# A change to a kernel

A Trainium2 kernel in raw Bass. Each change is traced through the code before it is run; then its result is given, and at the end why.

## The inputs

From the reference program:

~~~python
D_MODEL = 1024
BATCH = 1
SEQ = 256
DEPTH = 2
DEC_BATCH = 8
DEC_SEQ = 1
PAST_LEN = 2048
PAGE_SIZE = 128
MIX_DIM = 2 * D_MODEL
RWKV_DIM = MIX_DIM // 2
RWKV_HEAD = 64
RWKV_HEADS = RWKV_DIM // RWKV_HEAD
DECAY_LORA = 64
AAA_LORA = 64
GATE_LORA = 160
RWKV_PROJ = 3 * RWKV_DIM + DECAY_LORA + AAA_LORA + GATE_LORA
RWKV_GN_EPS = 64e-5
SC_DIM = MIX_DIM // 4
SC_WIDTH = 3
SC_PROJ = 3 * SC_DIM
SSM_DIM = MIX_DIM // 4
SSM_HEADDIM = 64
SSM_HEADS = SSM_DIM // SSM_HEADDIM
SSM_GROUPS = 2
SSM_STATE = 128
SSM_CONV = 4
SSM_CONV_DIM = SSM_DIM + 2 * SSM_GROUPS * SSM_STATE
SSM_PROJ = SSM_DIM + SSM_CONV_DIM + SSM_HEADS
SSD_CHUNK = 128
IN_COLS = RWKV_PROJ + SC_PROJ + SSM_PROJ
D_FF = 2816
NORM_EPS = 1e-6
kernel_name = 'hymba_rwkv7_shortconv_mamba2_macaron_step'
~~~

The reference program's inputs, by name, type and shape:

~~~text
x_prompt: float32 [1, 256, 1024]
x_sample: float32 [8, 1, 1024]
state_rwkv_shift: float32 [2, 8, 3360]
state_rwkv_wkv: float32 [2, 8, 16, 64, 64]
state_sc_buf: float32 [2, 8, 2, 512]
state_ssm_conv: float32 [2, 8, 3, 1024]
state_ssm: float32 [2, 8, 8, 64, 128]
norm_ffn1: float32 [2, 1024]
ffn1_w_in: float32 [2, 1024, 5632]
ffn1_w_out: float32 [2, 2816, 1024]
norm_mix: float32 [2, 1024]
w_in: float32 [2, 1024, 6440]
rwkv_mu: float32 [2, 3360]
rwkv_w0: float32 [2, 1024]
rwkv_w2: float32 [2, 64, 1024]
rwkv_a0: float32 [2, 1024]
rwkv_a2: float32 [2, 64, 1024]
rwkv_g2: float32 [2, 160, 1024]
rwkv_k_k: float32 [2, 1024]
rwkv_k_a: float32 [2, 1024]
rwkv_r_k: float32 [2, 16, 64]
rwkv_ln_w: float32 [2, 1024]
rwkv_ln_b: float32 [2, 1024]
sc_conv_w: float32 [2, 3, 512]
sc_norm: float32 [2, 512]
ssm_conv_w: float32 [2, 4, 1024]
ssm_conv_b: float32 [2, 1024]
ssm_dt_bias: float32 [2, 8]
ssm_A_log: float32 [2, 8]
ssm_D: float32 [2, 8]
ssm_norm: float32 [2, 512]
w_out: float32 [2, 2048, 1024]
norm_ffn2: float32 [2, 1024]
ffn2_w_in: float32 [2, 1024, 5632]
ffn2_w_out: float32 [2, 2816, 1024]
norm_final: float32 [1024]
~~~

## The kernel

This version passes the check below. Parts that the changes do not touch are left out, as marked.

~~~python
from contextlib import ExitStack
import numpy as np
import concourse.bass as bass
from concourse import mybir
F32 = mybir.dt.float32
F32R = mybir.dt.float32r
ALU = mybir.AluOpType
ACT = mybir.ActivationFunctionType
AX = mybir.AxisListType
P = 128
D = 1024
T = 256
NS = 8
N = T + NS
DEPTH = 2
KT = D // P
FF = 2816
FT = FF // P
HS = 64
RT = 8
# ... lines 21 to 28 left out
C = 64
NCH = T // C
# ... lines 31 to 37 left out
ROWS_B = (("sc_conv_w", 12), ("sc_norm", 4), ("ssm_conv_w", 32), ("ssm_conv_b", 8), ("ssm_norm", 4))
COL = {}
# ... lines 40 to 45 left out
def shape_constants():
    i = np.arange(P)
    same = (i[:, None] // C) == (i[None, :] // C)
    parts = {}
    parts["ident"] = np.eye(P)
# ... lines 51 to 61 stand in the diff
                                   np.where(i[None, :] >= i[:, None], 0.0, -1e30)], 1)
    one = np.zeros((P, 8, P))
    pair = np.zeros((P, 4, P))
    for h in range(8):
        one[h, h] = 1.0
        pair[h, h // 2, (h % 2) * HS:(h % 2 + 1) * HS] = 1.0
    parts["row8"] = one.reshape(P, -1)
    parts["pair8"] = pair.reshape(P, -1)
    parts["scan"] = np.tile((np.arange(C + 1) > 0) * 1.0, NCH)[None, :].repeat(P, 0)
    at, where = 0, {}
# ... lines 72 to 75 left out
CONST_WHERE = shape_constants()[1]
class Stage:
    def __init__(self, nc, tag):
        self.nc, self.tag, self.ctx, self.sems, self.named = nc, tag, ExitStack(), [], {}
    def __enter__(self):
        return self
    def sem(self, name):
        s = self.ctx.enter_context(self.nc.semaphore(f"{self.tag}_{name}"))
        self.sems.append(s)
        return s
    def s(self, name):
        if name not in self.named:
            self.named[name] = self.sem(name)
        return self.named[name]
    def sb(self, name, shape, dt=F32):
        return self.ctx.enter_context(self.nc.sbuf_tensor(f"{self.tag}_{name}", shape, dt))
# ... lines 92 to 99 left out
class Stream:
# ... lines 101 to 123 left out
        for (k, c0, w), src in self.pieces[p]:
# ... lines 125 to 143 left out
    def product(self, pe, n, out, x_hi, x_lo, start=True, stop=True):
        _, _, w, k = self.halves[n]
        pe.wait_ge(self.hi_ready, n + 1)
        pe.wait_ge(self.lo_ready[n % 2], n // 2 + 1)
        s = n % self.RING
        for j in range(k):
            pe.matmul(out, self.hi[:, s, j, 0:w], x_hi[:, j], start=start and j == 0, stop=False)
            pe.matmul(out, self.hi[:, s, j, 0:w], x_lo[:, j], start=False, stop=False)
            mm = pe.matmul(out, self.lo[:, s, j, 0:w], x_hi[:, j], start=False, stop=stop and j == k - 1)
        mm.then_inc(self.used, 1)
class Env:
    def const(self, name):
        at, n = CONST_WHERE[name]
        return self.cst[:, at:at + n]
# ... lines 158 to 198 left out
def ffn_stage(nc, env, layer, tag, gain, w_in, w_out):
    with Stage(nc, tag) as st:
        KP = FT // 2
# ... lines 202 to 214 left out
        ws = Stream(st, KP, pieces, halves)
# ... lines 216 to 222 left out
        IN = 2 * FT
        OUT = len(halves)
        with nc.Block() as block:
# ... lines 226 to 258 left out
            def _(dve):
# ... lines 260 to 281 left out
                for mt in range(KT):
                    c, off = mt // 2, mt % 2
# ... lines 284 to 291 left out
            def _(pe):
# ... lines 293 to 301 left out
                for n in range(IN, OUT):
                    c, kh, off = (n - IN) // 4, (n - IN) // 2 % 2, n % 2
                    mt = 2 * c + off
# ... lines 305 to 308 left out
def load_stage(nc, env, d):
    with Stage(nc, "load") as st:
        xp = st.sb("x_rows", [P, 2, D])
        xs = st.sb("x_sample_rows", [NS, D])
# ... lines 313 to 338 left out
def vector_stage(nc, env, layer, d):
    with Stage(nc, "vec") as st:
# ... lines 341 to 344 left out
        zeroed, landed = st.sem("rows_zeroed"), st.sem("rows_landed")
# ... lines 346 to 348 left out
        for which, group in ((0, ROWS_A), (1, ROWS_B)):
            for name, n in group:
                src = d[name][layer]
                at = COL[name] - which * P
                if name in ("rwkv_r_k", "sc_conv_w", "ssm_conv_w"):
                    src = src.rearrange("a b -> (a b)")
# ... lines 355 to 364 left out
        ps = env.ps
        nb = sum(n for _, n in ROWS_B)
# ... lines 367 to 420 left out
        ps = env.ps
# ... lines 422 to 484 left out
        ws = Stream(st, KT, pieces, halves)
# ... lines 486 to 489 left out
        zeroed, prev_in, act_read = st.sem("zeroed"), st.sem("prev_in"), st.sem("act_read")
        last_in, shifted, mu_done = st.sem("last_in"), st.sem("shifted"), st.sem("shift_mu_done")
        H = len(halves)
        ps = env.ps
# ... lines 494 to 576 left out
def short_mixers_stage(nc, env, mix, layer, d):
    with Stage(nc, "ssm") as st:
        s, ps = st.s, env.ps
        ident, ones, mean = env.const("ident"), env.const("ones"), env.const("mean")
# ... lines 581 to 587 left out
        one_row, cum = st.sb("one_row", [8, T]), st.sb("cum", [8, T])
        das = st.sb("dt_sample", [8, 2 * NS])
        tok = st.sb("tok_cum_dt", [P, 4, 8])
# ... lines 591 to 605 left out
        with nc.Block() as block:
# ... lines 607 to 628 left out
            def _(pool):
# ... lines 630 to 633 left out
                for m in range(4):
                    dec = spread[:, m, 0:NS].unsqueeze(2).to_broadcast([P, NS, P])
                    pool.tensor_tensor(hst[:, m], hst[:, m], dec, ALU.mult).then_inc(s("hst_decayed"), 1)
            @block.scalar
            def _(act):
# ... lines 639 to 665 left out
                for g in range(2):
                    act.wait_ge(s("ssm_ms"), g + 1)
                    act.wait_ge(s("sc_inv"), 1)
                    act.activation(root[:, g], ps[:, 4 + g, 0:N], ACT.Sqrt, bias=env.eps[:, 0:1],
                                   scale=D / 256).then_inc(s("ssm_root"), 1)
# ... lines 671 to 694 left out
                dve.tensor_copy(tok[:], ps[:, 4, 0:32].rearrange("p (a h) -> p a h", a=4)).then_inc(s("tok_in"), 1)
# ... lines 696 to 818 left out
            def _(pe):
# ... lines 820 to 898 left out
                for q in range(7):
                    if q >= 4:
                        pe.wait_ge(s("shift_rows_done"), q - 3)
                    for i in range(4 * q, min(4 * q + 4, XT)):
                        mm = pe.transpose(ps[0:9, 4 + q % 4, (i % 4) * P:(i % 4 + 1) * P], mix.last[:, i], ident)
                    mm.then_inc(s("shift_ps"), 1)
# ... lines 905 to 913 stand in the diff
        x_added = st.sem("x_added")
        with nc.Block() as block:
            @block.sync
            def _(sp):
                for p in range(len(pieces)):
                    ws.load(sp, p)
            @block.gpsimd
            def _(pool):
                for n in range(0, len(halves), 2):
                    ws.split_lo(pool, n)
            @block.scalar
# ... lines 925 to 933 stand in the diff
                        ws.split_lo(dve, n + 1)
                        ws.split_lo(dve, n + 3)
                    dve.wait_ge(ws.used, n + 1)
                    dve.tensor_tensor(env.x[:, mt], env.ps[:, mt % 4, 0:N], env.x[:, mt], ALU.add).then_inc(x_added, 1)
# ... lines 938 to 949 stand in the diff
    mix = Mix()
    def make(ctx, name, shape, dt=F32):
        return ctx.enter_context(nc.sbuf_tensor(name, shape, dt))
    with ExitStack() as ctx:
        mix.xs = make(ctx, "xs", [P, XT, N])
        mix.last = make(ctx, "last_rows", [P, XT, 9])
        mix.ys_hi = make(ctx, "y_short_hi", [P, MT - RT, N], F32R)
        mix.ys_lo = make(ctx, "y_short_lo", [P, MT - RT, N], F32R)
        with ExitStack() as short:
            mix.sc = make(short, "sc_proj", [P, 12, N])
            mix.z = make(short, "z", [P, 4, N])
            mix.xbc = make(short, "xbc", [P, 8, 3 + N])
# ... lines 962 to 969 stand in the diff
    with ExitStack() as ctx:
        def make(name, shape, dt=F32):
            return ctx.enter_context(nc.sbuf_tensor(name, shape, dt))
        mix.kkn = make("kk_normed", [P, RT, N])
        mix.nb = make("minus_b", [P, RT, N])
        mix.cum = make("cum_decay", [P, RT, NCH, C + 1])
        mix.sws = make("decay_gate_sample", [P, RT, NS])
        mix.g = make("gate", [P, RT, N])
        mix.bonus = make("bonus", [P, RT, N])
# ... lines 979 to 981 left out
def rwkv_prepare(nc, env, mix, layer, d):
    with Stage(nc, "rprep") as st:
        s, ps = st.s, env.ps
# ... lines 985 to 992 left out
        with nc.Block() as block:
# ... lines 994 to 1000 left out
            def _(pool):
                pool.memset(gates[:, :, :, 0:1], 0.0).then_inc(s("gates_zero"), 1)
                pool.memset(lnb[:], 0.5 * float(np.log(LN_SCALE))).then_inc(s("ln_bias"), 1)
            @block.scalar
            def _(act):
                act.activation(mix.xs[0:64, 24], mix.xs[0:64, 24], ACT.Tanh).then_inc(s("lr_done"), 1)
                act.activation(mix.xs[:, 25], mix.xs[:, 25], ACT.Sigmoid).then_inc(s("lr_done"), 1)
                act.activation(mix.xs[0:32, 26], mix.xs[0:32, 26], ACT.Sigmoid).then_inc(s("lr_done"), 1)
                act.wait_ge(s("gates_zero"), 1)
                for p in range(RT):
                    w_ps, a_ps, g_ps = (ps[:, 2 * i + p % 2, 0:N] for i in range(3))
# ... lines 1012 to 1028 left out
            def _(pe):
                pe.wait_ge(s("lora_in"), 64)
                pe.wait_ge(s("lr_done"), 3)
                for p in range(RT):
                    w_ps, a_ps, g_ps = (ps[:, 2 * i + p % 2, 0:N] for i in range(3))
# ... lines 1034 to 1052 left out
            def _(dve):
# ... lines 1054 to 1059 left out
                for p in range(RT):
                    dve.tensor_tensor_scan(mix.cum[:, p].rearrange("p c t -> p (c t)"), env.const("scan"),
                                           gates[:, p].rearrange("p c t -> p (c t)"), 0.0, ALU.mult,
                                           ALU.add).then_inc(s("cum_done"), 1)
                dve.wait_ge(s("lora_read"), 3 * RT)
                for p in range(RT):
                    if p >= 2:
                        dve.wait_ge(s("k_done"), p - 1)
                    dve.tensor_scalar(fac[:, p % 2], mix.nb[:, p], env.col("rwkv_k_a", p), env.oka[:, p:p + 1],
                                      ALU.mult, ALU.add).then_inc(s("fac_done"), 1)
# ... lines 1070 to 1085 left out
                dve.tensor_tensor(mix.kkn[:], mix.kkn[:], nrm[:], ALU.mult).then_inc(s("kkn_done"), 1)
                dve.wait_ge(s("kkn_done"), 1)
                dve.scalar_tensor_tensor(out=mix.nb[:], in0=mix.kkn[:], scalar=-1.0, in1=mix.nb[:], op0=ALU.mult,
                                         op1=ALU.mult).then_inc(s("nb_done"), 1)
def rwkv_pairs(nc, env, mix, layer, d):
    LV = len(LEVELS)
    with Stage(nc, "pair") as st:
        s, ps = st.s, env.ps
# ... lines 1094 to 1113 stand in the diff
                sp.wait_ge(s("fin_in"), 2 * RT)
                sp.dma_start(d["p_wkv"][layer, 0].rearrange("(m h) i j -> (h i) m j", h=2), fin[:]).then_inc(s("stored"), 16)
                sp.wait_ge(s("stored"), 16)
            @block.gpsimd
            def _(pool):
                def weigh(p):
                    b3 = p % 3
                    pool.wait_ge(s("pq_done"), 2 * p + 2)
                    if p >= 3:
                        pool.wait_ge(s("y_ps"), p - 2)
                    c4 = lambda a: a.rearrange("p (c t) -> p c t", c=NCH)
                    dec, inv = pq[:, b3, 0], pq[:, b3, 1, :, 1:C + 1]
                    for out, x0, x1 in ((ar[:, b3, 0], mix.kkn[:, p, 0:T], dec[:, :, 0:C]),
                                        (bk[:, b3, 0], mix.nb[:, p, 0:T], inv),
# ... lines 1128 to 1151 stand in the diff
                    if p >= 3:
                        act.wait_ge(s("st_in"), 8 * (p - 2))
# ... lines 1154 to 1361 stand in the diff
        state = st.sb("sample_wkv", [P, RT, NS, HS])
        eye = st.sb("eye64", [P, HS])
        diag = st.sb("diag", [P, 2, NS, HS])
        prod, outer = st.sb("prod", [P, NS, HS]), st.sb("outer", [P, NS, HS])
        sav = st.sb("sample_sa", [P, RT, NS])
        wdec = st.sb("sample_decay", [P, RT, NS])
        dev, sq = st.sb("deviation", [P, RT, N]), st.sb("dev_sq", [P, RT, N])
        y, k, v = mix.xs[:, 0:8], mix.xs[:, 8:16], mix.xs[:, 16:24]
        ident, head = env.const("ident"), env.const("head")
# ... lines 1371 to 1373 left out
        with nc.Block() as block:
# ... lines 1375 to 1383 left out
            def _(act):
                act.activation(wdec[:], mix.sws[:], ACT.Exp, scale=-DECAY).then_inc(s("wdec_done"), 1)
                act.wait_ge(s("dev_done"), RT)
                act.activation(sq[:], dev[:], ACT.Square).then_inc(s("dev_sq"), 1)
                for m in range(RT):
                    act.wait_ge(s("var_ps"), m + 1)
# ... lines 1390 to 1398 stand in the diff
                    pe.wait_ge(s("diag_done"), n + 1)
                    if n >= 4:
                        pe.wait_ge(s("row_used"), n - 3)
                    pe.matmul(ps[:, n % 4, :], head, diag[:, n % 2].rearrange("p b j -> p (b j)"), start=True,
# ... lines 1403 to 1415 left out
            def _(dve):
                dve.tensor_tensor(eye[:], ident[:, 0:HS], ident[:, HS:P], ALU.add).then_inc(s("eye"), 1)
                dve.wait_ge(s("eye"), 1)
                dve.wait_ge(s("wdec_done"), 1)
                n = [0]
                def row_diag(vec):
# ... lines 1422 to 1424 left out
                    dve.tensor_tensor(diag[:, i % 2], eye[:].unsqueeze(1).to_broadcast([P, NS, HS]),
                                      vec.unsqueeze(2).to_broadcast([P, NS, HS]), ALU.mult).then_inc(s("diag_done"), 1)
# ... lines 1427 to 1434 left out
                for m in range(RT):
# ... lines 1436 to 1459 left out
                    dve.tensor_tensor(stt, stt, outer[:], ALU.add).then_inc(s("state_new"), 1)
# ... lines 1461 to 1466 left out
                for m in range(RT):
                    dve.wait_ge(s("mean_ps"), m + 1)
                    dve.scalar_tensor_tensor(out=dev[:, m], in0=ps[:, 4 + m % 4, 0:N], scalar=-1.0 / HS, in1=y[:, m],
                                             op0=ALU.mult, op1=ALU.add).then_inc(s("dev_done"), 1)
                dve.wait_ge(s("rstd"), 1)
                dve.tensor_tensor(dev[:], dev[:], sq[:], ALU.mult).then_inc(s("normed"), 1)
                dve.wait_ge(s("normed"), 1)
                for m in range(RT):
                    dve.tensor_scalar(dev[:, m], dev[:, m], env.col("rwkv_ln_w", m), env.col("rwkv_ln_b", m), ALU.mult,
                                      ALU.add).then_inc(s("affine"), 1)
# ... lines 1477 to 1486 stand in the diff
    "p_conv": (DEPTH, 1, 3, D), "p_ssm": (DEPTH, 1, 8, HS, P),
    "s_shift": (DEPTH, NS, RWKV_PROJ), "s_wkv": (DEPTH, NS, 16, HS, HS), "s_sc": (DEPTH, NS, 2, SC),
    "s_conv": (DEPTH, NS, 3, D), "s_ssm": (DEPTH, NS, 8, HS, P),
}
def trunk(nc, d, stages=("ffn1", "mix", "ffn2")):
    with ExitStack() as ctx:
        def sb(name, shape, dt=F32):
            return ctx.enter_context(nc.sbuf_tensor(name, shape, dt))
        env = Env()
        env.cst = sb("cst", [P, sum(n for _, n in CONST_WHERE.values())])
        env.x = sb("x", [P, KT, N])
        env.eps = sb("eps", [P, 3])
        env.cols = sb("cols", [P, NCOLS])
        env.omu = sb("one_minus_mu", [P, XT])
        env.oka = sb("one_minus_ka", [P, RT])
        env.shift = sb("shift_state", [P, XT, NS])
        env.scb = sb("sc_state", [P, ST, 2 * NS])
        env.conv = sb("conv_state", [P, 8, 3 * NS])
        env.heads = sb("ssm_heads", [8, 5])
        env.dcol = sb("ssm_d", [P, 4])
        env.ps = ctx.enter_context(nc.psum_tensor("ps", [P, 8, 512], F32))
# ... lines 1508 to 1534 left out
~~~

## The check

Each version is built for the chip and then run in the instruction-level simulator with its race detector on. The run must end, and the outputs must be finite and agree with the reference within bounds. A version can fail by a data race, a semaphore race, a deadlock, NaN or inf, wrong values, a read of memory that it has not written, or a refusal by the build. The simulator fills memory that was never written with NaN and refuses most reads of bytes that still belong to an earlier tile. The race detector takes semaphore waits and drains, with what follows from them, as order. Queue order serves between TensorE's matmuls and transposes, except in the row-tile case below; on another engine it does not order a compute instruction's write after an earlier compute instruction's read, whatever the distance. It also counts as data races, when nothing orders them, two engines on one PSUM bank and 32-partition quadrant, reads included; two matmuls from different row tiles of one tiling mode into one bank and quadrant; and two Pool instructions in which different Q7 cores both read or both write the same 16 partitions, the cores being counted from each operand's start partition. A wait on an engine's compute instruction covers its earlier compute instructions. Most reads of SBUF or PSUM bytes last written under another tensor's name are refused, padding included.

## Change 1, to the kernel above

~~~diff
--- before.py
+++ after.py
@@ -51,11 +51,12 @@
     parts["mean"] = np.full((P, P), 1.0 / D)
     parts["ones"] = np.ones((P, P))
     parts["head"] = same * 1.0
-    parts["cau"] = np.concatenate([same & (i[:, None] < i[None, :]), same & (i[:, None] <= i[None, :])], 1) * 1.0
-    parts["low"] = (same & (i[:, None] > i[None, :])) * 1.0
+    parts["cau2"] = np.concatenate([same & (i[:, None] < i[None, :]), same & (i[:, None] <= i[None, :])], 1) * 1.0
+    parts["eye64"] = np.concatenate([np.eye(C), np.eye(C)], 0)
     def level(b):
         return ((i[:, None] // (2 * b)) == (i[None, :] // (2 * b))) & (i[:, None] % (2 * b) >= b) & (i[None, :] % (2 * b) < b)
     parts["first"] = np.concatenate([level(1), level(1).T], 1) * 1.0
+    parts["first_compact"] = np.concatenate([level(1)[0:C, 0:C]] * 2, 0) * 1.0
     parts["levels"] = np.concatenate([level(b).T for b in LEVELS], 1) * 1.0
     t = np.arange(T)
     parts["neg"] = np.concatenate([np.where(t[None, :] >= i[:, None], 0.0, -1e30),
@@ -905,9 +906,12 @@
 def output_stage(nc, env, mix, layer, d):
     with Stage(nc, "out") as st:
         w = d["w_out"][layer].rearrange("(k p) c -> p k c", p=P)
+        yr_hi = st.sb("y_rwkv_hi", [P, RT, N], F32R)
+        yr_lo = st.sb("y_rwkv_lo", [P, RT, N], F32R)
+        y_hi_done, y_lo_done = st.sem("y_hi_done"), st.sem("y_lo_done")
         pieces, halves = [], []
         for c in range(KT // 2):
-            for kh in range(2):
+            for kh in (1, 0):
                 halves += [(len(pieces), off * P, P, KT) for off in range(2)]
                 pieces.append([((KT, 0, 2 * P), w[:, kh * KT:(kh + 1) * KT, c * 2 * P:(c + 1) * 2 * P])])
         ws = Stream(st, KT, pieces, halves)
@@ -925,9 +929,15 @@
             def _(act):
                 for n in range(len(halves)):
                     ws.split_hi(act, n)
+                    if n < 4:
+                        act.activation(yr_hi[:, 2 * n:2 * n + 2], mix.xs[:, 2 * n:2 * n + 2], ACT.Copy).then_inc(y_hi_done, 1)
             @block.vector
             def _(dve):
                 ws.split_lo(dve, 1)
+                for n in range(4):
+                    dve.wait_ge(y_hi_done, n + 1)
+                    dve.tensor_tensor(yr_lo[:, 2 * n:2 * n + 2], mix.xs[:, 2 * n:2 * n + 2],
+                                      yr_hi[:, 2 * n:2 * n + 2].bitcast(F32), ALU.subtract).then_inc(y_lo_done, 1)
                 for mt in range(KT):
                     n = 4 * (mt // 2) + 2 + mt % 2
                     if mt % 2 == 0:
@@ -938,12 +948,15 @@
             @block.tensor
             def _(pe):
                 for n in range(len(halves)):
-                    c, kh, off = n // 4, n // 2 % 2, n % 2
+                    c, second, off = n // 4, n // 2 % 2, n % 2
                     mt = 2 * c + off
-                    if mt >= 4 and kh == 0:
+                    if mt >= 4 and not second:
                         pe.wait_ge(x_added, mt - 3)
-                    ws.product(pe, n, env.ps[:, mt % 4, 0:N], (mix.yr_hi, mix.ys_hi)[kh], (mix.yr_lo, mix.ys_lo)[kh],
-                               start=kh == 0, stop=kh == 1)
+                    if n == 2:
+                        pe.wait_ge(y_hi_done, 4)
+                        pe.wait_ge(y_lo_done, 4)
+                    ws.product(pe, n, env.ps[:, mt % 4, 0:N], (mix.ys_hi, yr_hi)[second], (mix.ys_lo, yr_lo)[second],
+                               start=not second, stop=second == 1)
 class Mix:
     pass
 def mix_stages(nc, env, layer, d):
@@ -962,8 +975,6 @@
             mix.dt = make(short, "dt", [8, N])
             projection_stage(nc, env, mix, layer, d)
             short_mixers_stage(nc, env, mix, layer, d)
-        mix.yr_hi = make(ctx, "y_rwkv_hi", [P, RT, N], F32R)
-        mix.yr_lo = make(ctx, "y_rwkv_lo", [P, RT, N], F32R)
         rwkv_stage(nc, env, mix, layer, d)
         output_stage(nc, env, mix, layer, d)
 def rwkv_stage(nc, env, mix, layer, d):
@@ -1094,20 +1105,22 @@
         pq = st.sb("decays", [P, 3, 2, NCH, C + 1])
         ar = st.sb("a_r", [P, 3, 2, T])
         bk = st.sb("b_k", [P, 3, 2, T])
-        tok = st.sb("tok", [P, 2, 3, 2, P])
-        nbr = st.sb("n_br", [P, 2, 2, 2, 2, P])
-        akr = st.sb("ak_kr", [P, 2, 2, 2, 2, P])
-        low = st.sb("n_low", [P, 4, P])
-        lev = st.sb("n_levels", [P, 4, LV, P])
-        x = st.sb("inverse", [P, 2, 2, 4, P])
-        t1 = st.sb("n_x", [P, 4, P])
+        tok = st.sb("tok", [P, 3, 3, 2, P])
+        gm = st.sb("products", [P, 3, 4, 4, P])
+        lev = st.sb("n_levels", [P, LV, 4, P])
+        xc = st.sb("inverse", [P, 2, 2, 4, C])
+        xtb = st.sb("inverse_t", [P, 2, 4, P])
+        t1c, t1b = st.sb("n_x", [P, 4, C]), st.sb("n_x_block", [P, 4, P])
         rhs = st.sb("rhs", [P, P])
         sa = st.sb("sa", [P, 2, 2, P])
         s0 = st.sb("state", [P, P])
         fin = st.sb("final_state", [P, RT, C])
         r, k, v = mix.xs[:, 0:8], mix.xs[:, 8:16], mix.xs[:, 16:24]
-        ident, cau, lowm = env.const("ident"), env.const("cau"), env.const("low")
-        first, levels = env.const("first"), env.const("levels")
+        ident, cau = env.const("ident"), env.const("cau2")
+        first, levels, eye = env.const("first"), env.const("levels"), env.const("eye64")
+        firstc = env.const("first_compact")
+        half = (slice(0, C), slice(C, P))
+        T1B, UB, GB, CB, YB, TB, SB = 0, 1, 2, 4, 5, 6, 7
         with nc.Block() as block:
             @block.sync
             def _(sp):
@@ -1128,24 +1141,24 @@
                                         (ar[:, b3, 1], r[:, p, 0:T], dec[:, :, 1:C + 1]),
                                         (bk[:, b3, 1], k[:, p, 0:T], inv)):
                         pool.tensor_tensor(c4(out), c4(x0), x1, ALU.mult).then_inc(s("weighed"), 1)
-                pool.memset(s0[:], 0.0).then_inc(s("s0_zero"), 1)
+                pool.memset(s0[:], 0.0).then_inc(s("zeroed"), 1)
+                pool.memset(t1b[:], 0.0).then_inc(s("zeroed"), 1)
                 weigh(0)
                 for p in range(RT):
-                    pool.wait_ge(s("masked"), 6 * p + 6)
-                    nt = nbr[:, p % 2, :, :, 0].rearrange("p q c t -> p (q c) t")
-                    if p >= 2:
-                        pool.wait_ge(s("sa_ps"), 4 * (p - 1))
-                    pool.tensor_tensor(x[:, p % 2, 0], low[:], first[:, 0:P].unsqueeze(1).to_broadcast([P, 4, P]),
-                                       ALU.mult).then_inc(s("first_done"), 1)
-                    pool.tensor_tensor(x[:, p % 2, 1], nt, first[:, P:2 * P].unsqueeze(1).to_broadcast([P, 4, P]),
-                                       ALU.mult).then_inc(s("first_done"), 1)
-                    if p:
-                        pool.wait_ge(s("t1_ps"), LV * p)
-                    for i in range(LV):
-                        pool.tensor_tensor(lev[:, :, i], nt, levels[:, i * P:(i + 1) * P].unsqueeze(1).to_broadcast([P, 4, P]),
-                                           ALU.mult).then_inc(s("lev_done"), 1)
                     if p + 1 < RT:
                         weigh(p + 1)
+                    pool.wait_ge(s("masked"), 4 * p + 4)
+                    nt = gm[:, p % 3, :, 0]
+                    def level(i):
+                        if p:
+                            pool.wait_ge(s("t1_ps"), LV * (p - 1) + i + 1)
+                        pool.tensor_tensor(lev[:, i], nt, levels[:, i * P:(i + 1) * P].unsqueeze(1).to_broadcast([P, 4, P]),
+                                           ALU.mult).then_inc(s("lev_done"), 1)
+                    level(0)
+                    pool.tensor_tensor(xtb[:, p % 2], nt, first[:, P:2 * P].unsqueeze(1).to_broadcast([P, 4, P]),
+                                       ALU.mult).then_inc(s("first_done"), 1)
+                    for i in range(1, LV):
+                        level(i)
             @block.scalar
             def _(act):
                 def decays(p):
@@ -1154,208 +1167,241 @@
                         act.wait_ge(s("weighed"), 4 * (p - 2))
                     for i, sign in enumerate((-DECAY, DECAY)):
                         act.activation(pq[:, p % 3, i], mix.cum[:, p], ACT.Exp, scale=sign).then_inc(s("pq_done"), 1)
-                def tokens(p):
-                    act.wait_ge(s("tok_ps"), 2 * p + 1)
-                    if p >= 2:
-                        act.wait_ge(s("y_ps"), p - 1)
-                    act.activation(tok[:, p % 2, 0:2].rearrange("p a c f -> p (a c f)"), ps[:, 6, :],
-                                   ACT.Copy).then_inc(s("tok_in"), 1)
-                    act.wait_ge(s("tok_ps"), 2 * p + 2)
-                    act.activation(tok[:, p % 2, 2].rearrange("p c f -> p (c f)"), ps[:, 6, 0:T],
-                                   ACT.Copy).then_inc(s("tok_in"), 1)
+                def tokens(p, part):
+                    act.wait_ge(s("tok_ps"), 2 * p + part + 1)
+                    dst, w = (tok[:, p % 3, 0:2], 512) if part == 0 else (tok[:, p % 3, 2:3], T)
+                    act.activation(dst.rearrange("p a c f -> p (a c f)"), ps[:, TB, 0:w], ACT.Copy).then_inc(s("tok_in"), 1)
                 def t1_copy(p, i):
                     n = LV * p + i
                     act.wait_ge(s("t1_ps"), n + 1)
                     if n:
                         act.wait_ge(s("u_ps"), n)
-                    act.activation(t1[:].rearrange("p q t -> p (q t)"), ps[:, 0, :], ACT.Copy).then_inc(s("t1_in"), 1)
+                    act.activation(t1c[:].rearrange("p q t -> p (q t)"), ps[:, T1B, 0:4 * C], ACT.Copy).then_inc(s("t1c_in"), 1)
                 def rhs_copy(p, c):
-                    w, n = slice(C * (c % 2), C * (c % 2) + C), 4 * p + c
+                    w, n = half[c % 2], 4 * p + c
                     act.wait_ge(s("rhs_ps"), n + 1)
-                    act.activation(rhs[w], ps[w, 3, 0:P], ACT.Copy).then_inc(s("rhs_in"), 1)
+                    act.activation(rhs[w], ps[w, SB, 0:P], ACT.Copy).then_inc(s("rhs_in"), 1)
                 def sa_copy(p, c):
-                    w, n = slice(C * (c % 2), C * (c % 2) + C), 4 * p + c
+                    w, n = half[c % 2], 4 * p + c
                     act.wait_ge(s("sa_ps"), n + 1)
-                    act.activation(sa[w, p % 2, c // 2], ps[w, 4, 0:P], ACT.Copy).then_inc(s("sa_in"), 1)
+                    act.activation(sa[w, p % 2, c // 2], ps[w, TB, 0:P], ACT.Copy).then_inc(s("sa_in"), 1)
                 def state_copy(p, c):
                     n = 4 * p + c
                     act.wait_ge(s("st_ps"), n + 1)
-                    act.wait_ge(s("s0_zero"), 1)
+                    act.wait_ge(s("zeroed"), 2)
                     if p and c == 0:
                         act.wait_ge(s("fin_ps"), p)
                     for h in range(2):
-                        q = slice(C * h, C * h + C)
-                        act.activation(s0[q, q], ps[q, 7, q], ACT.Copy,
+                        q = half[h]
+                        act.activation(s0[q, q], ps[q, SB, q], ACT.Copy,
                                        scale=pq[q, p % 3, 0, c, C:C + 1]).then_inc(s("st_in"), 1)
                 def final_copy(p):
                     act.wait_ge(s("fin_ps"), p + 1)
                     for h in range(2):
-                        q = slice(C * h, C * h + C)
-                        act.activation(fin[q, p], ps[q, 7, q], ACT.Copy).then_inc(s("fin_in"), 1)
+                        q = half[h]
+                        act.activation(fin[q, p], ps[q, SB, q], ACT.Copy).then_inc(s("fin_in"), 1)
                 decays(0)
-                for p in range(RT + 1):
-                    if p < RT:
-                        tokens(p)
-                    if p + 1 < RT:
-                        decays(p + 1)
+                for g in range(RT + 2):
+                    l, c = g - 1, g - 2
                     for i in range(LV):
-                        if p < RT:
-                            t1_copy(p, i)
-                        if p and i:
-                            state_copy(p - 1, i - 1)
-                        if p and i < NCH:
-                            rhs_copy(p - 1, i)
-                            sa_copy(p - 1, i)
-                    if p:
-                        final_copy(p - 1)
+                        if 0 <= l < RT:
+                            t1_copy(l, i)
+                        if c >= 0 and i:
+                            state_copy(c, i - 1)
+                        if c >= 0 and i < NCH:
+                            rhs_copy(c, i)
+                        if g < RT and i < 2:
+                            tokens(g, i)
+                        if c >= 0 and i < NCH:
+                            sa_copy(c, i)
+                        if i == 1 and g + 1 < RT:
+                            decays(g + 1)
+                    if c >= 0:
+                        final_copy(c)
             @block.vector
             def _(dve):
-                for p in range(RT + 1):
-                    if p < RT:
-                        if p >= 2:
-                            dve.wait_ge(s("y_ps"), p - 1)
-                        if p:
-                            dve.wait_ge(s("first_done"), 2 * p)
-                        for q in range(2):
-                            dve.wait_ge(s("g_ps"), 2 * p + q + 1)
-                            two = lambda a: a.unsqueeze(1).to_broadcast([P, 2, 2 * P])
-                            for b, dst in ((0, nbr), (1, akr)):
-                                dve.tensor_tensor(dst[:, p % 2, q].rearrange("p c k t -> p c (k t)"),
-                                                  ps[:, b, :].rearrange("p (c t) -> p c t", c=2), two(cau),
-                                                  ALU.mult).then_inc(s("masked"), 1)
-                            dve.tensor_tensor(low[:, 2 * q:2 * q + 2], ps[:, 2, 0:2 * P].rearrange("p (c t) -> p c t", c=2),
-                                              lowm.unsqueeze(1).to_broadcast([P, 2, P]), ALU.mult).then_inc(s("masked"), 1)
-                        dve.wait_ge(s("first_done"), 2 * p + 2)
-                        xt = x[:, p % 2].rearrange("p a q t -> p (a q) t")
-                        dve.tensor_tensor(xt, xt, ident.unsqueeze(1).to_broadcast([P, 8, P]), ALU.add).then_inc(s("x_up"), 1)
-                        for i in range(LV):
-                            dve.wait_ge(s("x_up"), (LV + 1) * p + i + 1)
-                            dve.wait_ge(s("u_ps"), LV * p + i + 1)
-                            if i < LV - 1:
-                                dve.tensor_tensor(xt, xt, ps[:, 1:3, :].rearrange("p a (q t) -> p (a q) t", q=4),
-                                                  ALU.add).then_inc(s("x_up"), 1)
-                            else:
-                                dve.tensor_tensor(x[:, p % 2, 1], x[:, p % 2, 1],
-                                                  ps[:, 2, :].rearrange("p (q t) -> p q t", q=4), ALU.add).then_inc(s("x_up"), 1)
-                    if p:
-                        dve.wait_ge(s("y_ps"), p)
-                        dve.tensor_copy(r[:, p - 1, 0:T], ps[:, 5, 0:T]).then_inc(s("y_in"), 1)
+                def mask(p, j):
+                    dve.wait_ge(s("g_ps"), 4 * p + j + 1)
+                    if p >= 3 and j == 0:
+                        dve.wait_ge(s("y_ps"), p - 2)
+                    dve.tensor_tensor(gm[:, p % 3, j].rearrange("p (a k) t -> p a (k t)", a=2),
+                                      ps[:, GB + j % 2, :].rearrange("p (a t) -> p a t", a=2),
+                                      cau[:].unsqueeze(1).to_broadcast([P, 2, 2 * P]), ALU.mult).then_inc(s("masked"), 1)
+                def t1_block(p, i):
+                    n = LV * p + i
+                    dve.wait_ge(s("t1c_in"), n + 1)
+                    for w in half:
+                        dve.tensor_copy(t1b[w, :, w], t1c[w]).then_inc(s("t1b_in"), 1)
+                def update(p, i):
+                    n = LV * p + i
+                    dve.wait_ge(s("u_ps"), n + 1)
+                    dve.wait_ge(s("x_up"), n + p)
+                    a = 0 if i < LV - 1 else 1
+                    dst = xc[:, p % 2, a:2].rearrange("p a q t -> p (a q t)")
+                    dve.tensor_tensor(dst, dst, ps[:, UB, a * T:2 * T], ALU.add).then_inc(s("x_up"), 1)
+                    if i < LV - 1:
+                        dve.wait_ge(s("x_up"), n + p + 1)
+                        for w in half:
+                            dve.tensor_copy(xtb[w, p % 2, :, w], xc[w, p % 2, 1]).then_inc(s("xtb_up"), 1)
+                def start(p):
+                    four = lambda a: a.unsqueeze(1).to_broadcast([P, 4, C])
+                    if p >= 2:
+                        dve.wait_ge(s("sa_ps"), 4 * (p - 1))
+                    dve.wait_ge(s("c_ps"), 2 * p + 2)
+                    dve.tensor_tensor(xc[:, p % 2, 0], ps[:, CB, 0:4 * C].rearrange("p (q t) -> p q t", q=4), four(firstc),
+                                      ALU.mult).then_inc(s("start"), 1)
+                    dve.wait_ge(s("first_done"), p + 1)
+                    dve.tensor_tensor(xtb[:, p % 2], xtb[:, p % 2], ident.unsqueeze(1).to_broadcast([P, 4, P]),
+                                      ALU.add).then_inc(s("start"), 1)
+                    dve.wait_ge(s("start"), 4 * p + 1)
+                    dve.tensor_tensor(xc[:, p % 2, 0], xc[:, p % 2, 0], four(eye), ALU.add).then_inc(s("x_up"), 1)
+                    dve.wait_ge(s("start"), 4 * p + 2)
+                    for w in half:
+                        dve.tensor_copy(xc[w, p % 2, 1], xtb[w, p % 2, :, w]).then_inc(s("start"), 1)
+                dve.wait_ge(s("zeroed"), 2)
+                for g in range(RT + 2):
+                    l, c = g - 1, g - 2
+                    for i in range(LV):
+                        if 0 <= l < RT:
+                            t1_block(l, i)
+                        if g < RT and i < 4:
+                            mask(g, i)
+                        if 0 <= l < RT:
+                            update(l, i)
+                    if g < RT:
+                        start(g)
+                    if c >= 0:
+                        dve.wait_ge(s("y_ps"), c + 1)
+                        dve.tensor_copy(r[:, c, 0:T], ps[:, YB, 0:T]).then_inc(s("y_in"), 1)
             @block.tensor
             def _(pe):
-                def turn(p):
-                    pe.wait_ge(s("weighed"), 4 * p + 4)
-                    if p:
-                        pe.wait_ge(s("tok_in"), 2 * p)
-                    for i in range(2):
+                def turn(p, part):
+                    if part == 0:
+                        pe.wait_ge(s("weighed"), 4 * p + 4)
+                    if p or part:
+                        pe.wait_ge(s("tok_in"), 2 * p + part)
+                    src = [bk[:, p % 3, 0], bk[:, p % 3, 1]] if part == 0 else [v[:, p]]
+                    for i, x0 in enumerate(src):
                         for cp in range(2):
-                            mm = pe.transpose(ps[:, 6, (2 * i + cp) * P:(2 * i + cp + 1) * P],
-                                              bk[:, p % 3, i, cp * P:(cp + 1) * P], ident)
+                            at = (2 * i + cp) * P
+                            mm = pe.transpose(ps[:, TB, at:at + P], x0[:, cp * P:(cp + 1) * P], ident)
                     mm.then_inc(s("tok_ps"), 1)
-                    pe.wait_ge(s("tok_in"), 2 * p + 1)
-                    for cp in range(2):
-                        mm = pe.transpose(ps[:, 6, cp * P:(cp + 1) * P], v[:, p, cp * P:(cp + 1) * P], ident)
-                    mm.then_inc(s("tok_ps"), 1)
-                def gram(p, q):
-                    h = slice(C * q, C * q + C)
-                    if q:
-                        pe.wait_ge(s("masked"), 6 * p + 3)
-                    elif p:
-                        pe.wait_ge(s("x_up"), (LV + 1) * p)
-                    for cp in range(2):
-                        c = slice(cp * P, cp * P + P)
-                        pe.matmul(ps[:, 0, cp * T:cp * T + T], bk[h, p % 3, 0, c], ar[h, p % 3, :, c], start=True, stop=True)
-                        pe.matmul(ps[:, 1, cp * T:cp * T + T], bk[h, p % 3, 1, c], ar[h, p % 3, :, c], start=True, stop=True)
-                        mm = pe.matmul(ps[:, 2, c], ar[h, p % 3, 0, c], bk[h, p % 3, 0, c], start=True, stop=True)
-                    mm.then_inc(s("g_ps"), 1)
+                def gram(p, j):
+                    h, cp, bank = half[j // 2], j % 2, GB + j % 2
+                    c, n = slice(cp * P, cp * P + P), 4 * p + j
+                    if n >= 2:
+                        pe.wait_ge(s("masked"), n - 1)
+                    if j == 0:
+                        pe.wait_ge(s("weighed"), 4 * p + 4)
+                        if p:
+                            pe.wait_ge(s("start"), 4 * p)
+                    pe.matmul(ps[:, bank, 0:T], bk[h, p % 3, 0, c], ar[h, p % 3, :, c], start=True, stop=True)
+                    pe.matmul(ps[:, bank, T:2 * T], bk[h, p % 3, 1, c], ar[h, p % 3, :, c], start=True,
+                              stop=True).then_inc(s("g_ps"), 1)
+                    if j == 2:
+                        pe.wait_ge(s("c_ps"), 2 * p + 1)
+                    for w in range(2):
+                        t = slice(cp * P + w * C, cp * P + w * C + C)
+                        mm = pe.matmul(ps[half[w], CB, j * C:j * C + C], ar[h, p % 3, 0, t], bk[h, p % 3, 0, t], start=True,
+                                       stop=True)
+                    if j % 2:
+                        mm.then_inc(s("c_ps"), 1)
                 def level_t1(p, i):
-                    pe.wait_ge(s("x_up"), (LV + 1) * p + i + 1)
-                    pe.wait_ge(s("lev_done"), LV * p + i + 1)
-                    if i == 0:
-                        pe.wait_ge(s("masked"), 6 * p + 6)
-                    else:
-                        pe.wait_ge(s("t1_in"), LV * p + i)
+                    n = LV * p + i
+                    pe.wait_ge(s("x_up"), n + p + 1)
+                    pe.wait_ge(s("lev_done"), n + 1)
+                    if n:
+                        pe.wait_ge(s("t1c_in"), n)
                     for q in range(4):
-                        mm = pe.matmul(ps[:, 0, q * P:(q + 1) * P], lev[:, q, i], x[:, p % 2, 0, q], start=True, stop=True)
+                        mm = pe.matmul(ps[:, T1B, q * C:(q + 1) * C], lev[:, i, q], xc[:, p % 2, 0, q], start=True, stop=True)
                     mm.then_inc(s("t1_ps"), 1)
                 def level_u(p, i):
-                    pe.wait_ge(s("t1_in"), LV * p + i + 1)
+                    n = LV * p + i
+                    pe.wait_ge(s("t1c_in"), n + 1)
+                    pe.wait_ge(s("x_up"), n + p + 1)
+                    if i == 0:
+                        pe.wait_ge(s("start"), 4 * p + 4)
+                    else:
+                        pe.wait_ge(s("xtb_up"), 2 * ((LV - 1) * p + i))
+                    if i < LV - 1:
+                        for q in range(4):
+                            pe.matmul(ps[:, UB, q * C:(q + 1) * C], xtb[:, p % 2, q], t1c[:, q], start=True, stop=True)
+                    pe.wait_ge(s("t1b_in"), 2 * n + 2)
                     for q in range(4):
-                        c = slice(q * P, (q + 1) * P)
-                        if i < LV - 1:
-                            pe.matmul(ps[:, 1, c], x[:, p % 2, 1, q], t1[:, q], start=True, stop=True)
-                        mm = pe.matmul(ps[:, 2, c], t1[:, q], x[:, p % 2, 1, q], start=True, stop=True)
+                        mm = pe.matmul(ps[:, UB, T + q * C:T + (q + 1) * C], t1b[:, q], xc[:, p % 2, 1, q], start=True, stop=True)
                     mm.then_inc(s("u_ps"), 1)
                 def chunk_rhs(p, c):
-                    cp, w, n = c // 2, slice(C * (c % 2), C * (c % 2) + C), 4 * p + c
+                    cp, w, n = c // 2, half[c % 2], 4 * p + c
                     if c == 0:
                         pe.wait_ge(s("x_up"), (LV + 1) * (p + 1))
                         pe.wait_ge(s("tok_in"), 2 * p + 2)
-                    if n:
-                        pe.wait_ge(s("rhs_in"), n)
+                        if p:
+                            pe.wait_ge(s("fin_in"), 2 * p)
+                    else:
+                        pe.wait_ge(s("st_in"), 2 * n)
                     for h in range(2):
-                        f = slice(C * h, C * h + C)
-                        mm = pe.matmul(ps[w, 3, f], akr[:, p % 2, h, cp, 0, w], tok[:, p % 2, 2, cp, f], start=h == 0,
+                        f = half[h]
+                        mm = pe.matmul(ps[w, SB, f], gm[:, p % 3, 2 * h + cp, 2, w], tok[:, p % 3, 2, cp, f], start=h == 0,
                                        stop=c == 0, skip_group_check=True)
                     if c:
-                        pe.wait_ge(s("st_in"), 2 * n)
-                        mm = pe.matmul(ps[w, 3, 0:P], ar[:, p % 3, 0, c * C:c * C + C], s0[:], start=False, stop=True,
+                        mm = pe.matmul(ps[w, SB, 0:P], ar[:, p % 3, 0, c * C:c * C + C], s0[:], start=False, stop=True,
                                        skip_group_check=True)
                     mm.then_inc(s("rhs_ps"), 1)
                     if c % 2 == 0:
                         if p and c == 0:
                             pe.wait_ge(s("y_in"), p)
                         for h in range(2):
-                            f = slice(C * h, C * h + C)
-                            pe.matmul(ps[f, 5, cp * P:cp * P + P], tok[:, p % 2, 2, cp, f], akr[:, p % 2, h, cp, 1],
+                            f = half[h]
+                            pe.matmul(ps[f, YB, cp * P:cp * P + P], tok[:, p % 3, 2, cp, f], gm[:, p % 3, 2 * h + cp, 3],
                                       start=c == 0, stop=False, skip_group_check=True)
                     if c:
-                        pe.matmul(ps[:, 5, c * C:c * C + C], s0[:], ar[:, p % 3, 1, c * C:c * C + C], start=False, stop=False,
+                        pe.matmul(ps[:, YB, c * C:c * C + C], s0[:], ar[:, p % 3, 1, c * C:c * C + C], start=False, stop=False,
                                   skip_group_check=True)
                 def chunk_sa(p, c):
-                    cp, w, n = c // 2, slice(C * (c % 2), C * (c % 2) + C), 4 * p + c
+                    cp, w, n = c // 2, half[c % 2], 4 * p + c
                     pe.wait_ge(s("rhs_in"), n + 1)
-                    if n:
-                        pe.wait_ge(s("sa_in"), n)
+                    pe.wait_ge(s("tok_in"), 2 * min(p + 3, RT) if c else min(2 * (p + 2) + 1, 2 * RT))
                     for h in range(2):
-                        f = slice(C * h, C * h + C)
-                        mm = pe.matmul(ps[w, 4, f], x[w, p % 2, 1, 2 * h + cp, w], rhs[w, f], start=True, stop=True)
+                        f = half[h]
+                        mm = pe.matmul(ps[w, TB, f], xc[w, p % 2, 1, 2 * h + cp], rhs[w, f], start=True, stop=True)
                     mm.then_inc(s("sa_ps"), 1)
                 def chunk_state(p, c):
-                    cp, w, n = c // 2, slice(C * (c % 2), C * (c % 2) + C), 4 * p + c
-                    if c == 0 and p:
-                        pe.wait_ge(s("fin_in"), 2 * p)
+                    cp, w, n = c // 2, half[c % 2], 4 * p + c
                     if c:
-                        pe.matmul(ps[:, 7, 0:P], ident, s0[:], start=True, stop=False)
-                    pe.matmul(ps[:, 7, 0:P], tok[w, p % 2, 1, cp], tok[w, p % 2, 2, cp], start=c == 0, stop=False)
+                        pe.matmul(ps[:, SB, 0:P], ident, s0[:], start=True, stop=False)
+                    pe.matmul(ps[:, SB, 0:P], tok[w, p % 3, 1, cp], tok[w, p % 3, 2, cp], start=c == 0, stop=False)
                     pe.wait_ge(s("sa_in"), n + 1)
-                    pe.matmul(ps[:, 7, 0:P], tok[w, p % 2, 0, cp], sa[w, p % 2, cp], start=False,
+                    pe.matmul(ps[:, SB, 0:P], tok[w, p % 3, 0, cp], sa[w, p % 2, cp], start=False,
                               stop=True).then_inc(s("st_ps"), 1)
                     if c % 2:
                         for h in range(2):
-                            f = slice(C * h, C * h + C)
-                            mm = pe.matmul(ps[f, 5, cp * P:cp * P + P], sa[:, p % 2, cp, f], nbr[:, p % 2, h, cp, 1],
+                            f = half[h]
+                            mm = pe.matmul(ps[f, YB, cp * P:cp * P + P], sa[:, p % 2, cp, f], gm[:, p % 3, 2 * h + cp, 1],
                                            start=False, stop=c == 3, skip_group_check=True)
                         if c == 3:
                             mm.then_inc(s("y_ps"), 1)
-                for p in range(RT + 1):
-                    if p < RT:
-                        turn(p)
-                        gram(p, 0)
-                        gram(p, 1)
+                for g in range(RT + 2):
+                    l, c = g - 1, g - 2
                     for i in range(LV):
-                        if p < RT:
-                            level_t1(p, i)
-                        if p and i:
-                            chunk_state(p - 1, i - 1)
-                        if p and i < NCH:
-                            chunk_rhs(p - 1, i)
-                        if p < RT:
-                            level_u(p, i)
-                        if p and i < NCH:
-                            chunk_sa(p - 1, i)
-                    if p:
-                        pe.wait_ge(s("st_in"), 8 * p)
-                        pe.transpose(ps[:, 7, 0:P], s0[:], ident).then_inc(s("fin_ps"), 1)
+                        if 0 <= l < RT:
+                            level_t1(l, i)
+                        if c >= 0 and i:
+                            chunk_state(c, i - 1)
+                        if c >= 0 and i < NCH:
+                            chunk_rhs(c, i)
+                        if g < RT and i < 2:
+                            turn(g, i)
+                        if g < RT and i == 0:
+                            gram(g, 0)
+                        if 0 <= l < RT:
+                            level_u(l, i)
+                        if c >= 0 and i < NCH:
+                            chunk_sa(c, i)
+                        if g < RT and i < 3:
+                            gram(g, i + 1)
+                    if c >= 0:
+                        pe.wait_ge(s("st_in"), 8 * (c + 1))
+                        pe.transpose(ps[:, SB, 0:P], s0[:], ident).then_inc(s("fin_ps"), 1)
 def rwkv_finish(nc, env, mix, layer, d):
     with Stage(nc, "rfin") as st:
         s, ps = st.s, env.ps
@@ -1390,9 +1436,6 @@
                     act.activation(sq[:, m], ps[:, m % 4, 0:N], ACT.Ln, bias=env.eps[:, 1:2], scale=1.0 / HS).then_inc(s("var_ln"), 1)
                 act.wait_ge(s("var_ln"), RT)
                 act.activation(sq[:], sq[:], ACT.Exp, scale=-0.5).then_inc(s("rstd"), 1)
-                for m in range(RT):
-                    act.wait_ge(s("y_out"), m + 1)
-                    act.activation(mix.yr_hi[:, m], dev[:, m], ACT.Copy).then_inc(s("y_hi"), 1)
             @block.tensor
             def _(pe):
                 for n in range(RT * V):
@@ -1477,10 +1520,7 @@
                 dve.wait_ge(s("affine"), RT)
                 step(dve.tensor_tensor(dev[:], dev[:], mix.bonus[:], ALU.add))
                 for m in range(RT):
-                    dve.tensor_tensor(dev[:, m], dev[:, m], mix.g[:, m], ALU.mult).then_inc(s("y_out"), 1)
-                for m in range(RT):
-                    dve.wait_ge(s("y_hi"), m + 1)
-                    dve.tensor_tensor(mix.yr_lo[:, m], dev[:, m], mix.yr_hi[:, m].bitcast(F32), ALU.subtract).then_inc(s("y_lo"), 1)
+                    dve.tensor_tensor(y[:, m], dev[:, m], mix.g[:, m], ALU.mult).then_inc(s("y_out"), 1)
 OUTS = {
     "y_prompt": (1, T, D), "y_sample": (NS, 1, D),
     "p_shift": (DEPTH, 1, RWKV_PROJ), "p_wkv": (DEPTH, 1, 16, HS, HS), "p_sc": (DEPTH, 1, 2, SC),
~~~

### Trace

1. Hunks in order.
   - Constants: `cau` becomes `cau2`, `low` goes, `eye64` and `first_compact` come in.
   - `output_stage`: `yr_hi` and `yr_lo` become stage tensors. The piece order is (1, 0), ACT makes the hi part, DVE the lo part, and PE waits for both at `n == 2`.
   - `mix_stages`: two tensors of [P, 8, 264] are dropped.
   - `rwkv_pairs` buffers: `tok` and `gm` have 3 slots, and `lev`, `xc`, `xtb`, `t1c` and `t1b` are new shapes. Banks are T1B 0, UB 1, GB 2-3, CB 4, YB 5, TB 6, SB 7.
   - Pool: it zeroes `s0` and `t1b`, weighs the next pair before the masks, and makes levels one by one.
   - ACT: a loop over `g` in 0..9 with `l = g - 1`, `c = g - 2`. `decays(g + 1)` moves into `i == 1`.
   - DVE and PE: the same three-stage pipeline. The new semaphores are `zeroed`, `t1c_in`, `t1b_in`, `xtb_up`, `start` and `c_ps`.
   - `rwkv_finish`: the split into hi and lo is removed, and y goes to `mix.xs[:, 0:8]`.

2. Space and constants. `cau2` is 256 columns as before. `low` frees 128, and `eye64` and `first_compact` add 64 + 64, so the constant tensor keeps its width. Taking LV as 5 (LEVELS is not printed), the pair stage had 1536 + 2048 + 2048 + 512 + 2560 + 2048 + 512 = 11264 floats for the replaced buffers. It now has 2304 + 6144 + 2560 + 1024 + 1024 + 256 + 512 = 13824. That is 10240 bytes more, while 2·8·264·4 = 16896 bytes leave the enclosing scope. The stage shrinks on balance. The output stage holds those 16896 bytes as before.

3. Output stage. Is `yr_lo` made before the product reads it? ACT increments `y_hi_done` four times, DVE waits for n + 1 each time, and PE at n = 2 waits for 4 and 4. Could ACT wait in `split_hi` for ring slots that PE frees only after n = 2? The fourth copy follows `split_hi(act, 3)`. PE uses halves 0 and 1 before it stops at n = 2, so at most two have been released. RING is in a part left out, and whether four splits can run by then is not decided by printed lines. The piece order matches `(mix.ys_hi, yr_hi)[second]`, since kh = 1 is the short half.

4. Pool against PE on `lev` and `xtb`. For pair p, `level(i)` waits `t1_ps >= LV * (p - 1) + i + 1`, which is the read of `lev[:, i]` by pair p - 1. For `xtb[:, p % 2]`, the last reader is `level_u(p - 2, 4)`. PE issues it before `level_t1(p - 1, 0)`, whose increment Pool has awaited in `level(0)`. DVE's updates of that slot come before mask(p, 3), covered by `masked >= 4 * p + 4`. Both are ordered.

5. Pool loop ahead of PE. `weigh(p + 1)` asks for `pq_done >= 2 * p + 4` and, from pair 3 on, `y_ps >= p - 1`. For pair 3, in Pool's trip p = 2, that is `pq_done >= 8` and `y_ps >= 1`. `y_ps` reaches 1 at `chunk_state(0, 3)`, which PE issues in g = 2, i = 4. That alone does not form a cycle, because Pool has already made pair 1's levels. The wait for `pq_done` leads to ACT.

6. ACT by hand. The helper prints as `def decays(p):`, then `if p >= 3:`, `act.wait_ge(s("st_in"), 8 * (p - 2))`, then a wait on `weighed` for 4·(p - 2), then the two Exp writes to `pq[:, p % 3, i]`. The diff leaves these guards alone.
   - Before the loop: decays(0), no guard.
   - g = 0, i = 1: decays(1), no guard.
   - g = 1, i = 1: decays(2), no guard.
   - g = 2, c = 0: i = 0 does `t1_copy(1, 0)`, `rhs_copy(0, 0)`, `tokens(2, 0)`, `sa_copy(0, 0)`. i = 1 does `t1_copy(1, 1)`, `state_copy(0, 0)`, `rhs_copy(0, 1)`, `tokens(2, 1)`, `sa_copy(0, 1)`, then `decays(3)`.

7. What does decays(3) ask? `st_in >= 8 * (3 - 2)` = 8. Who increments `st_in`? Only `state_copy`, once per h, so 2 per chunk, and it runs on ACT itself. At g = 2, i = 1 only `state_copy(0, 0)` has been issued, and nothing for earlier pairs because c was negative. The value can be at most 2. The copies for chunks 1, 2 and 3 of pair 0 stand at i = 2, 3 and 4 of the same group, behind this wait on the same in-order queue. No other engine can raise the count.

8. Is the guard needed at all, or could the count include other steps? In the old loop, `decays(p + 1)` in trip p asked for 8·(p - 1), which is the state copies of pairs 0..p - 2. Those were finished in trips up to p - 1, because the chunk pair was p - 1. The new chunk pair is g - 2, so pair g - 2 is exactly the one in progress. The guard protects `scale=pq[q, p % 3, 0, c, C:C + 1]` in slot 0, which decays(3) would overwrite.

9. What follows: ACT halts at `st_in` = 2. PE issues `chunk_state(0, 1)` in i = 2 and then `chunk_rhs(0, 2)` waits for `st_in >= 4`, which never comes. DVE waits for `t1c_in`, and Pool waits for `pq_done >= 8`. Every engine stands still.

10. Is anything certain before that? Masks: `gram(p, j)` waits `masked >= n - 1` with two banks, so n = 2 waits for 1, the drain of the same bank. `start(p)` reads `CB` after `c_ps >= 2 * p + 2`, and the next `gram` at j = 0 waits `start >= 4 * p`. In the first group, `t1b` and `s0` are zeroed before DVE's wait `zeroed >= 2`. `tokens` and `turn` alternate on bank 6, with `tok_in` between them. In g = 2, `chunk_sa(0, 0)` asks `tok_in >= min(5, 16)` = 5, which is `tokens(2, 0)` done, and it is placed ahead of `sa_copy(0, 0)` on ACT. For c = 1 it asks for 6, met by `tokens(2, 1)`. The path to decays(3) is therefore open and is reached.

11. Weighing. Most hazards around the new slots are closed by counts. The self-wait of ACT in g = 2 is certain on every schedule: it needs 8 where 2 is the most possible, with the remaining increments behind it. The unseen ring depth in the output stage comes later and cannot matter first. The forecast is a hang in the pair stage of the first layer.

Verdict before the run: it deadlocks (chance of passing: 3 in 100).

### Result

The version failed with a data race.

~~~text
RaceCondition: Single-core race (core 0)
READ(pair_inverse) without proper synchronization with prior op WRITE(pair_inverse) which is DVE instruction #484, but this READ is only synchronized with DVE instructions through #482.
Prior Instruction I-7011 : DVE TensorTensor wait:S[pair_x_up]>=0 out=[dt.float32@pair_inverse_set:[[1024, 128], [1, 512]]] in=[dt.float32@pair_inverse_set:[[1024, 128], [1, 512]], dt.float32@ps_set+512:[[4096, 128], [1, 512]]] op=AluOpType.add  update:S[pair_x_up]++1
Current Instruction I-7013 : DVE TensorCopy wait:S[pair_x_up]>=1 out=[dt.float32@pair_inverse_t_set:[[1024, 64], [128, 4], [1, 64]]] in=[dt.float32@pair_inverse_set+256:[[1024, 64], [1, 256]]]  update:S[pair_xtb_up]++1
~~~

## Trying a fix

I-7011 is `update(0, 0)`: it adds bank `UB` into `xc`. I-7013 copies `xc` column 256 onward into `xtb`, waiting only for `x_up >= 1`. `start(0)` has already raised `x_up` to 1, so that add makes it 2. In general `start` gives one count per pair and each update one, so `update(p, i)` begins at n + p + 1 and ends at n + p + 2. The change wrote both DVE waits one too low. Queue position does not order the copy's read, so the second wait must ask n + p + 2, the first n + p + 1. PE's `x_up` waits already count `start`. Steps 6 to 8 of the trace also hold: `decays(3)` needs eight `st_in` counts ahead of their `state_copy` calls, so `decays` must follow the level loop.

~~~diff
--- before.py
+++ after.py
@@ -1215,6 +1215,6 @@
                         if c >= 0 and i < NCH:
                             sa_copy(c, i)
-                        if i == 1 and g + 1 < RT:
-                            decays(g + 1)
+                    if g + 1 < RT:
+                        decays(g + 1)
                     if c >= 0:
                         final_copy(c)
@@ -1236,10 +1236,10 @@
                     n = LV * p + i
                     dve.wait_ge(s("u_ps"), n + 1)
-                    dve.wait_ge(s("x_up"), n + p)
+                    dve.wait_ge(s("x_up"), n + p + 1)
                     a = 0 if i < LV - 1 else 1
                     dst = xc[:, p % 2, a:2].rearrange("p a q t -> p (a q t)")
                     dve.tensor_tensor(dst, dst, ps[:, UB, a * T:2 * T], ALU.add).then_inc(s("x_up"), 1)
                     if i < LV - 1:
-                        dve.wait_ge(s("x_up"), n + p + 1)
+                        dve.wait_ge(s("x_up"), n + p + 2)
                         for w in half:
                             dve.tensor_copy(xtb[w, p % 2, :, w], xc[w, p % 2, 1]).then_inc(s("xtb_up"), 1)
~~~

The copy now waits for the add it reads, and both counts are reached by earlier DVE work. After the loop, all four `state_copy` calls of pair g - 2 stand ahead of `decays(g + 1)`, so its count of 8 * (g - 1) is met. Pool then weighs pair g + 1 late in group g; `start(g)` follows, and no ACT or PE step of that group needs it. Bank and slot counts recount cleanly. The unprinted ring depth and helpers remain a risk. Chance of passing: 80 in 100.

The patched version passed the check.

The run confirms the patched version as a whole, though it was not run on a chip; no run tested the `decays` move alone. The second `x_up` wait cures the race, while the first was already covered through `u_ps`.

## Why change 1 failed

The rule is the check's: on an engine other than TensorE, a later read is ordered after an earlier write only by a wait or drain, with what follows from it. Before the change, the add of each level had no copy behind it. The next read of `x` by DVE, in the next level, stood behind a wait for `(LV + 1) * p + i + 1`, which counted the add before it.

The second fault has its own rule: a wait on an in-order queue cannot be met by increments that the same queue makes later. The old loop ran `decays(p + 1)` beside chunk pair p - 1 and needed pairs up to p - 2, already finished.

Whether a chip is harmed by the race is open. The Trainium skill's VectorE page says that DRAIN does not make a same-engine read-after-write safe, and measured about the last 32 bf16 columns of a tile just written as stale in a copy of its tail. Here the first copy begins 256 columns before the end, so the measured case does not settle this one.

The trace in hindsight. Step 10 asked "Is anything certain before that?" and went through masks, start, zeroing and tokens, but never `update`. No step counted `x_up`, although step 1 should have flagged the added waits `n + p` and `n + p + 1`. PE's `level_t1` waits for `n + p + 1` before level i, so the printed code shows that this value precedes the update and cannot cover its add.

The deadlock of steps 6 to 9 recounts correctly. It stands at g = 2, while `update(0, 0)` runs at g = 1, so the race is met first. The hang itself was not run: the patched version removed both faults at once.

Step 4 names `level_u(p - 2, 4)` as last PE reader of `xtb`; `if i < LV - 1` makes it level 3 when LV is 5. The ordering still holds.

To carry over. When a rewrite adds a read behind a write on the same engine, TensorE aside, find the wait or drain that covers the write. Where that is a wait on the write's own semaphore, count up to and including that write's increment and compare it with the wait's number. After finding a later hang, still count every new wait in the earlier trips.
